# A change to a kernel

A Trainium2 kernel in Tile. Each change is traced through the code before it is run; then its result is given, and at the end why.

## The inputs

From the reference program:

~~~python
D_MODEL = 2048
BATCH = 1
SEQ = 128
DEPTH = 2
DEC_BATCH = 1
DEC_SEQ = 128
PAST_LEN = 128
GRID_W = 64
HEAD_DIM = 128
NA_HEADS = 4
GQA_Q_HEADS = 8
GQA_KV_HEADS = 2
GQA_GROUP = GQA_Q_HEADS // GQA_KV_HEADS
DIFF_HEADS = 4
DIFF_QK_DIM = HEAD_DIM // 2
NA_KH = 8
NA_KW = 16
NA_QC = NA_KW
NA_CB = 2 * NA_KW
Q_BLOCK = 128
D_FF = 4 * D_MODEL
ROPE_THETA = 10000.0
EPS = 1e-6
N_MOD = 6
NEG_BIG = -1e30
NA_W = NA_HEADS * HEAD_DIM
GQA_QW = GQA_Q_HEADS * HEAD_DIM
GQA_KVW = GQA_KV_HEADS * HEAD_DIM
DIFF_W = DIFF_HEADS * HEAD_DIM
D_IN = 3 * NA_W + GQA_QW + 2 * GQA_KVW + 3 * DIFF_W
D_MIX = NA_W + GQA_QW + DIFF_W
IN_SPLITS = (NA_W, 2 * NA_W, 3 * NA_W,
             3 * NA_W + GQA_QW,
             3 * NA_W + GQA_QW + GQA_KVW,
             3 * NA_W + GQA_QW + 2 * GQA_KVW,
             3 * NA_W + GQA_QW + 2 * GQA_KVW + DIFF_W,
             3 * NA_W + GQA_QW + 2 * GQA_KVW + 2 * DIFF_W)
kernel_name = "hybrid_diffusion_prefix_trunk_step"
~~~

The reference program's inputs, by name, type and shape:

~~~text
x_prompt: float32 [1, 128, 2048]
x_sample: float32 [1, 128, 2048]
c: float32 [1, 2048]
cache_na_k: float32 [1, 2, 128, 4, 128]
cache_na_v: float32 [1, 2, 128, 4, 128]
cache_gqa_k: float32 [1, 2, 128, 2, 128]
cache_gqa_v: float32 [1, 2, 128, 2, 128]
cache_diff_k: float32 [1, 2, 128, 4, 128]
cache_diff_v: float32 [1, 2, 128, 4, 128]
c_ctx: float32 [2048]
w_ada: float32 [2, 2048, 12288]
b_ada: float32 [2, 12288]
norm_g: float32 [2, 4, 2048]
w_in: float32 [2, 2048, 4608]
w_out: float32 [2, 2048, 2048]
na_rpb: float32 [2, 4, 15, 31]
gqa_q_g: float32 [2, 128]
gqa_k_g: float32 [2, 128]
diff_lam: float32 [2, 4, 64]
diff_g: float32 [2, 128]
w_up: float32 [2, 2048, 8192]
w_down: float32 [2, 8192, 2048]
~~~

## The kernel

This version passes the check below. Parts that the changes do not touch are left out, as marked.

~~~python
import math
from contextlib import ExitStack
import numpy as np
import concourse.bass as bass
import concourse.tile as tile
from concourse import mybir
from concourse._compat import with_exitstack
F32 = mybir.dt.float32
F32R = mybir.dt.float32r
BF16 = mybir.dt.bfloat16
AF = mybir.ActivationFunctionType
ALU = mybir.AluOpType
AX = mybir.AxisListType
PSUM = bass.MemoryType.PSUM
DRAM = bass.MemoryType.DRAM
L = 2
D = 2048
P = 128
KT = D // P
EPS = 1e-6
NEG = -1e30
NRAW = 5
NW = 3
NTMP = 3
NB = 4
NB0, TAIL = 0, 3
DV0, DV1, NDV = 10, 112, 3
NACC = 4
N3, N2 = 8, 16
C_ID, C_SEL, C_GC, C_GS, C_DC, C_DS, C_MK, C_LO, C_SV, C_END = 0, 128, 160, 288, 416, 480, 544, 608, 609, 865
def _consts():
    c = np.zeros((P, C_END), np.float32)
    c[:, C_ID:C_ID + P] = np.eye(P, dtype=np.float32)
    for g in range(4):
        for v in range(2):
            c[32 * g + v, C_SEL + v] = c[32 * g + v, C_SEL + 2 + v] = 1.0
            for r in (v, 2 + v):
                c[32 * g + r, C_SV + P * v:C_SV + P * (v + 1)] = 1.0
            c[32 * g + 2 + v, C_LO] = -1.0
    t = np.arange(P)
    for half, co, so in ((32, C_GC, C_GS), (16, C_DC, C_DS)):
        inv = (np.float32(10000.0) ** (-np.arange(half, dtype=np.float32) / np.float32(half))).astype(np.float32)
        for ab, pos in enumerate((t // 64, t % 64)):
            ang = (pos.astype(np.float32)[:, None] * inv[None, :]).astype(np.float32)
            cs, sn = np.cos(ang).astype(np.float32), np.sin(ang).astype(np.float32)
            o = 2 * half * ab
            c[:, co + o:co + o + half] = cs
            c[:, co + o + half:co + o + 2 * half] = cs
            c[:, so + o:so + o + half] = -sn
            c[:, so + o + half:so + o + 2 * half] = sn
    qc = (t % 64)[:, None]
    kc = np.arange(64)[None, :]
    ws = np.clip(qc - 8, 0, 48)
    c[:, C_MK:C_MK + 64] = np.where((kc >= ws) & (kc < ws + 16), np.float32(0.0), np.float32(NEG))
    return c
@with_exitstack
def trunk(ctx: ExitStack, tc: tile.TileContext, I, O):
    nc = tc.nc
    pe, act, dve, pool = nc.tensor, nc.scalar, nc.vector, nc.gpsimd
    const = ctx.enter_context(tc.tile_pool(name="const", bufs=1))
    wp = ctx.enter_context(tc.tile_pool(name="wp", bufs=1))
    sp = ctx.enter_context(tc.tile_pool(name="sp", bufs=1))
    ps = ctx.enter_context(tc.tile_pool(name="ps", bufs=1, space=PSUM))
    dp = ctx.enter_context(tc.tile_pool(name="dp", bufs=1, space=DRAM))
    def sb(shape, tag, bufs=1, dt=F32):
        return sp.tile(shape, dt, tag=tag, bufs=bufs, name=tag)
    def psm():
        return ps.tile([P, 512], F32, tag="m", bufs=7 - NACC, name="m")
    cs = const.tile([P, C_SV], F32, name="cs")
    ident = cs[:, C_ID:C_ID + P]
    sv = const.tile([P, 2 * P], F32R, name="sv")
    x = [None, None]
    xd = [I["xp"], I["xs"]]
    sT = const.tile([P, KT, 32], F32, name="sT")
    baT = const.tile([P, L, 96], F32, name="baT")
    ngT = const.tile([P, L, 4, KT], F32, name="ngT")
    hf = const.tile([P, 8], F32, name="hf")
    mods = [[const.tile([P, KT, 2], F32, name=f"mod{l}_{i}") for i in range(4)] for l in range(L)]
    biasB = const.tile([P, 4, P], F32, name="biasB")
    bcs = const.tile([P, 3, P], F32, name="bcs")
    lam = const.tile([P, 1], F32, name="lam")
    ssA = [const.tile([P, 2, 4], F32, name=f"ssA{i}") for i in range(2)]
    st1 = const.tile([P, 8], F32, name="st1")
    def rstd(out, ss, n, width):
        dve.tensor_scalar(out, ss, 1.0 / n, EPS, ALU.mult, ALU.add)
        pool.tensor_tensor(out, out, hf[:, 0:width], ALU.pow)
    def tr(out, in_):
        pe.transpose(out, in_, ident)
    def startup():
# ... lines 90 to 92 left out
        svf = sb([P, 512], "tmp", NTMP)
# ... lines 94 to 102 left out
    def ada_mm(l, sec, blk, kq, raw):
        if kq == 0:
            ada_live["ps"] = ps.tile([P, 512], F32, tag="ada", bufs=1, name="ada")
        pa = ada_live["ps"]
        for g in range(4):
            pe.matmul(pa[32 * g:32 * g + 32, :], sT[:, 4 * kq + g, :], raw[:, g * 512:(g + 1) * 512],
                      start=(kq == 0), stop=(kq == 3), tile_position=(0, 32 * g))
        if kq == 3:
            pt = sb([P, 512], "pt")
            act.activation(pt, pa, AF.Copy)
            fast.append(ada_post(l, sec, blk, pt))
    gcs = {}
    def ada_post(l, sec, blk, pt):
        if sec in (2, 5):
            w = 0 if sec == 2 else 1
            if blk == 0:
                gb = sb([P, 512], "gb")
                gg = sb([P, 512], "gg")
                nc.sync.dma_start(gb, I["gb"][l, w])
                nc.sync.dma_start(gg, I["gg"][l, w])
                gcs[(l, w)] = (sb([P, 512], "gc", dt=F32R), gb, gg)
            gc, gb, gg = gcs[(l, w)]
            yield
            m = psm()
            r = slice(32 * blk, 32 * blk + 32)
            pe.matmul(m[r, :], cs[:, C_SEL:C_SEL + 32], pt, start=True, stop=True, tile_position=(0, 32 * blk))
            yield
            t, h = sb([P, 512], "tmp", NTMP), sb([P, 512], "tmp", NTMP, F32R)
            dve.tensor_tensor(t[r, :], m[r, :], gb[r, :], ALU.add)
            dve.tensor_tensor(t[r, :], t[r, :], gg[r, :], ALU.mult)
            act.activation(h[r, :], t[r, :], AF.Copy)
            dve.scalar_tensor_tensor(gc[r, :], h[r, :].bitcast(F32), cs[r, C_LO:C_LO + 1], t[r, :], ALU.mult, ALU.add)
        else:
            yield
            m = psm()
            for j in range(4):
                tr(m[:, j * P:(j + 1) * P], pt[:, j * P:(j + 1) * P])
            yield
            red = st1[:, 0:8].rearrange("p (j v) -> p j v", v=2)
            dve.tensor_reduce(red, m.rearrange("p (j g c) -> p j c g", g=4, c=32)[:, :, 0:2, :], AX.X, ALU.add)
            mod_fin(l, sec, blk, red)
    def mod_fin(l, sec, blk, red):
        w = 0 if sec < 3 else 1
        is_sc = sec in (1, 4)
        dst = mods[l][2 * w + (0 if is_sc else 1)]
        k0 = 4 * blk
        for v in range(2):
            b = baT[:, l, 16 * sec + k0:16 * sec + k0 + 4]
            o = dst[:, k0:k0 + 4, v]
            if is_sc:
                dve.scalar_tensor_tensor(o, red[:, :, v], 1.0, b, ALU.add, ALU.add)
                dve.tensor_tensor(o, o, ngT[:, l, 2 * w, k0:k0 + 4], ALU.mult)
            else:
                dve.tensor_tensor(o, red[:, :, v], b, ALU.add)
    sB = [None, None]
    dv_live = {}
    def load_sb():
        for v in range(2):
            sB[v] = sb([P, D], "stg", 4)
            nc.sync.dma_start(sB[v], I["crow"][v:v + 1, :].to_broadcast([P, D]))
        for v in range(2):
            act.activation(sB[v], sB[v], AF.Silu)
    def dv_mul(l, sec, blk, j, raw, release):
        if j == 0:
            dv_live["a"] = sb([P, 4, 2, 2], "aacc", 2)
        a = dv_live["a"]
        for v in range(2):
            for h in range(2):
                c = slice(h * 1024, (h + 1) * 1024)
                o = raw[:, c] if v else sb([P, 1024], "tmp", NTMP, BF16)
                dve.scalar_tensor_tensor(o, raw[:, c], 1.0, sB[v][:, c], ALU.mult, ALU.mult,
                                         accum_out=a[:, j, v, h:h + 1])
                if v and h:
                    release()
                yield
        if j == 3:
            red = st1[:, 0:8].rearrange("p (j v) -> p j v", v=2)
            dve.tensor_reduce(red, a, AX.X, ALU.add)
            if sec in (2, 5):
                yield from gate_fin(l, sec, blk, red)
            else:
                mod_fin(l, sec, blk, red)
    def gate_fin(l, sec, blk, red):
        w = 0 if sec == 2 else 1
        gt = sb([P, 4, 32], "ck")
        dve.memset(gt, 0.0)
        k0 = 4 * blk
        for v in range(2):
            dve.tensor_tensor(gt[:, :, v], red[:, :, v], baT[:, l, 16 * sec + k0:16 * sec + k0 + 4], ALU.add)
            dve.tensor_tensor(gt[:, :, v], gt[:, :, v], ngT[:, l, 2 * w + 1, k0:k0 + 4], ALU.mult)
        dve.tensor_copy(gt[:, :, 2:4], gt[:, :, 0:2])
        if blk == 0:
            gcs[(l, w)] = (sb([P, 512], "gc", dt=F32R),)
        gc = gcs[(l, w)][0]
        yield
        m = psm()
        r = slice(32 * blk, 32 * blk + 32)
        for j in range(4):
            pe.matmul(m[r, j * P:(j + 1) * P], gt[:, j, :], ident, start=True, stop=True,
                      tile_position=(0, 32 * blk))
        yield
        h = sb([P, 512], "tmp", NTMP, F32R)
        act.activation(h[r, :], m[r, :], AF.Copy)
        dve.scalar_tensor_tensor(gc[r, :], h[r, :].bitcast(F32), cs[r, C_LO:C_LO + 1], m[r, :], ALU.mult, ALU.add)
    XT = [None] * 4
    xr = [None, None]
    nt = [None]
    def new_xt():
        for f in range(4):
            XT[f] = sb([P, 4, 2, 256], f"XT{f}", dt=F32R)
    def make_xt(l, w, f):
        scl, sh = mods[l][2 * w], mods[l][2 * w + 1]
        c = slice(512 * f, 512 * f + 512)
        for s in range(2):
            r = xr[s][:, s:s + 1]
            xn, t = nt[0][:, 2 * s], nt[0][:, 2 * s + 1]
            if s == 0:
                dve.tensor_scalar(xn, x[s][:, c], r, None, ALU.mult)
            else:
                act.activation(xn, x[s][:, c], AF.Copy, scale=r)
            m = psm()
            for j in range(4):
                k = 4 * f + j
                tr(m[:, j * P:(j + 1) * P], xn[:, j * P:(j + 1) * P])
            step = 2 if f == 0 else 4
            for j in range(4):
                k = 4 * f + j
                jc = slice(j * P, (j + 1) * P)
                if s == 0:
                    dve.tensor_scalar(t[:, jc], m[:, jc], scl[:, k, s:s + 1], sh[:, k, s:s + 1], ALU.mult, ALU.add)
                else:
                    act.activation(t[:, jc], m[:, jc], AF.Identity, bias=sh[:, k, s:s + 1], scale=scl[:, k, s:s + 1])
                if (j + 1) % step == 0:
                    j0 = j + 1 - step
                    tv = t[:, j0 * P:(j + 1) * P].rearrange("p (j q) -> p j q", j=step)
                    hi = XT[f][:, j0:j + 1, 0, s * P:(s + 1) * P]
                    act.activation(hi, tv, AF.Copy)
                    dve.tensor_tensor(XT[f][:, j0:j + 1, 1, s * P:(s + 1) * P], tv, hi.bitcast(F32), ALU.subtract)
    def pre_norm_first():
        nt[0] = sb([P, 4, 512], "big", 5)
        for s in range(2):
            x[s] = sb([P, D], "big", 5)
            nc.sync.dma_start(x[s], xd[s])
        for s in range(2):
            r = st2()
            ss2 = st2()
            for n in range(4):
                j = sb([P, 512], "tmp", NTMP)
                act.activation(j, x[s][:, 512 * n:512 * n + 512], AF.Square, accum_out=ss2[:, n:n + 1])
            dve.tensor_reduce(r[:, s:s + 1], ss2[:, 0:4], AX.X, ALU.add)
            rstd(r[:, s:s + 1], r[:, s:s + 1], D, 1)
            xr[s] = r
    def st2():
        return sb([P, 8], "st2", 8)
    def gate_bc(l, w, s, n):
        m = psm()
        gc = gcs[(l, w)][0]
        r = slice(32 * n, 32 * n + 32)
        pe.matmul(m, sv[r, P * s:P * (s + 1)], gc[r, :], start=True, stop=True,
                  tile_position=(32 * n, 0))
        return m
    def store_x():
        for s in range(2):
            xd[s] = dp.tile([P, D], F32, tag="xd", bufs=4, name="xd")
            nc.sync.dma_start(xd[s], x[s])
    def load_x():
        for s in range(2):
            x[s] = sb([P, D], "stg", 4)
            nc.sync.dma_start(x[s], xd[s])
    def residual(rows, ss, last):
        if not last:
            nt[0] = sb([P, 4, 512], "big", 5)
        for s in range(2):
            r = st2()
            dve.tensor_reduce(r[:, 0:1], ss[:, s, :], AX.X, ALU.add)
            rstd(r[:, 0:1], r[:, 0:1], D, 1)
            ss2 = st2()
            for n in range(4):
                c = slice(n * 512, (n + 1) * 512)
                dve.scalar_tensor_tensor(x[s][:, c], rows[s][:, c], r[:, 0:1], x[s][:, c], ALU.mult, ALU.add)
                if last:
                    nc.sync.dma_start(O["yp" if s == 0 else "ys"][:, c], x[s][:, c])
                else:
                    act.activation(rows[s][:, c], x[s][:, c], AF.Square, accum_out=ss2[:, n:n + 1])
            if not last:
                xr[s] = st2()
                dve.tensor_reduce(xr[s][:, s:s + 1], ss2[:, 0:4], AX.X, ALU.add)
                rstd(xr[s][:, s:s + 1], xr[s][:, s:s + 1], D, 1)
    class Group:
        def __init__(self, ntile, nk, lhs, done, seg=None):
            self.n, self.nk, self.lhs, self.done = ntile, nk, lhs, done
            self.seg = nk if seg is None else seg
            self.acc = None
            self.cnt = 0
        def run(self, steps):
            if self.acc is None:
                self.acc = [[ps.tile([P, 512], F32, tag="acc", bufs=NACC, name="acc") for _ in range(self.n)]
                            for _ in range(2)]
            q, i0 = divmod(self.cnt, self.seg)
            end = i0 + len(steps) == self.seg
            for s in range(2):
                for n in range(self.n):
                    a = self.acc[s][n]
                    for i, (kt, wh, wl) in enumerate(steps):
                        first, last = i0 + i == 0, i0 + i == self.seg - 1
                        c = slice(n * 512, (n + 1) * 512)
                        xh, xl = self.lhs(kt, s, 0), self.lhs(kt, s, 1)
                        pe.matmul(a, xh, wh[:, c], start=first, stop=False)
                        pe.matmul(a, xh, wl[:, c], start=False, stop=False)
                        pe.matmul(a, xl, wh[:, c], start=False, stop=last)
                    if end:
                        self.done(s, n, a, q)
            self.cnt += len(steps)
            if end:
                self.acc = None
        def left(self):
            return self.seg - self.cnt % self.seg
    class UpGroup:
        def __init__(self, done):
            self.done = done
            self.acc = None
            self.cnt = 0
        n = 1
        def run(self, steps):
            if self.acc is None:
                self.acc = [ps.tile([P, 512], F32, tag="acc", bufs=NACC, name="acc") for _ in range(2)]
            end = self.cnt + len(steps) == KT
            for f in range(4):
                a = self.acc[f // 2][:, f % 2 * 256:f % 2 * 256 + 256]
                c = slice(f * P, (f + 1) * P)
                for i, (kt, wh, wl) in enumerate(steps):
                    first = f % 2 == 0 and self.cnt + i == 0
                    last = f % 2 == 1 and self.cnt + i == KT - 1
                    xh, xl = XT[kt // 4][:, kt % 4, 0, :], XT[kt // 4][:, kt % 4, 1, :]
                    pe.matmul(a, wh[:, c], xh, start=first, stop=False)
                    pe.matmul(a, wh[:, c], xl, start=False, stop=False)
                    pe.matmul(a, wl[:, c], xh, start=False, stop=last)
                if end and f % 2:
                    self.done(f // 2, self.acc[f // 2])
            self.cnt += len(steps)
        def left(self):
            return KT - self.cnt
    def lhs_of(tiles, base=0):
        def f(kt, s, p):
            k = kt - base
            return tiles[k // 4][:, k % 4, p, s * P:(s + 1) * P]
# ... lines 349 to 353 left out
        t = sb([P, 512], "tmp", NTMP)
        u = sb([P, 512], "tmp", NTMP)
# ... lines 356 to 368 left out
            j = sb([P, 512], "tmp", NTMP)
# ... lines 370 to 386 left out
        act.activation(dst, mv, AF.Copy, scale=1.0 if scale is None else scale)
    def load_cache(nm, l, w):
        t = sb([P, 512], "ck" if nm.endswith("k") else "cv")
# ... lines 390 to 399 left out
        wk = sb([P, 2, 4, 256], "big", 5)
# ... lines 401 to 453 left out
        ck = load_cache("c_gqa_k", l, 256)
        cv = load_cache("c_gqa_v", l, 256)
# ... lines 456 to 483 left out
        ck = load_cache("c_na_k", l, 512)
        cv = load_cache("c_na_v", l, 512)
# ... lines 486 to 509 left out
    def diff(l, stq, stkv, oT):
        ck = load_cache("c_diff_k", l, 512)
        cv = load_cache("c_diff_v", l, 512)
# ... lines 513 to 526 left out
        for s in range(2):
# ... lines 528 to 531 left out
            wk = sb([P, 2, 4, 256], "big", 5)
# ... lines 533 to 585 left out
            o = sb([P, 512], "tmp", NTMP)
# ... lines 587 to 590 left out
            o = sb([P, 512], "tmp", NTMP)
# ... lines 592 to 596 left out
            for h in range(4):
                tr(m[:, h * P:(h + 1) * P], o[:, h * P:(h + 1) * P])
            yield
            split_out(oT[3], s, m)
    def layer_consts(l):
        li = 0.8 - 0.6 * math.exp(-0.3 * l)
        for i, nm in enumerate(("qg", "kg", "dg")):
            nc.sync.dma_start(bcs[:, i, :], I[nm][l:l + 1, :].to_broadcast([P, P]))
        dve.tensor_scalar(bcs[:, 2, :], bcs[:, 2, :], 1.0 - li, None, ALU.mult)
        tg = ("big", 5) if l == 0 else ("stg", 4)
        lf = sb([P, 512], *tg)
        nc.sync.dma_start(lf[:, 0:256], I["lam"][l:l + 1, :].to_broadcast([P, 256]))
        lv = lf[:, 0:256].rearrange("p (a b d) -> p a b d", a=2, b=2)
        pv = lf[:, 256:384].rearrange("p (a d) -> p a d", a=2)
        dve.tensor_tensor(pv, lv[:, :, 0, :], lv[:, :, 1, :], ALU.mult)
        r = st2()
        dve.tensor_reduce(r[:, 0:2], pv, AX.X, ALU.add)
        act.activation(r[:, 0:2], r[:, 0:2], AF.Exp)
        dve.tensor_tensor(lam, r[:, 0:1], r[:, 1:2], ALU.subtract)
        dve.tensor_scalar(lam, lam, li, None, ALU.add)
        rz = lf[0:12, 384:511]
        dve.memset(rz, 0.0)
        nc.sync.dma_start(rz[:, 48:79], I["rpb"][l])
        sc = dp.tile([12, 64, 127], F32, tag="rpbz", bufs=1, name="rpbz")
        nc.sync.dma_start(sc, rz.unsqueeze(1).to_broadcast([12, 64, 127]))
        for rq in range(2):
            for rk in range(2):
                row = rk - rq + 1
                b0 = sc[row:row + 1, 0, 63:127]
                src = bass.AP(tensor=b0.tensor, offset=b0.offset, ap=[[126, 64], [3 * 64 * 127, 4], [1, 64]])
                nc.sync.dma_start(biasB[rq * 64:(rq + 1) * 64, :, rk * 64:(rk + 1) * 64], src)
        bv = biasB.rearrange("p h (r c) -> p (h r) c", r=2)
        dve.tensor_tensor(bv, bv, cs[:, C_MK:C_MK + 64].unsqueeze(1).to_broadcast([P, 8, 64]), ALU.add)
    items = []
    fast, slow, dvq = [], [], []
    def step_list(lst, n):
        for _ in range(n):
            if not lst:
                return
            try:
                next(lst[0])
            except StopIteration:
                lst.pop(0)
    def drain(g):
        while g in slow or g in fast:
            step_list(fast, 1)
            step_list(slow, 1)
    def call(fn):
        items.append(("call", fn))
    def ada_items(l, secblks):
        return [("ada", I["w_ada"][l, sec * 4 + blk, kq], (l, sec, blk, kq)) for sec, blk in secblks for kq in range(4)]
    def dv_items(l, w):
        blocks = modblocks(0) + modblocks(1) + gateblocks(1)
        return [("dv", I["w_adaT"][blocks.index(b), j], (l, *b, j)) for b in w for j in range(4)]
    def modblocks(w):
        return [(3 * w + i, f) for f in range(4) for i in range(2)]
    def gateblocks(w):
        return [(3 * w + 2, b) for b in range(4)]
    def ahead(ada):
        held = []
        def load():
            for i, it in enumerate(ada):
                t = sb([P, 2048], f"XT{i}")
                nc.sync.dma_start(t, it[1])
                held.append(t)
        def use():
            for t, it in zip(held, ada):
                ada_mm(*it[2], t)
                step_list(fast, 1)
        return load, use
    def weave(trunk_items, fill, tail=0):
        nf = len(fill) - tail
        nt = sum(1 for i in trunk_items if i[0] == "t")
        t = used = 0
        for it in trunk_items:
            items.append(it)
            if it[0] == "t":
                t += 1
                while used < nf and used * nt < t * nf:
                    items.append(fill[used])
                    used += 1
        items.extend(fill[used:])
    def tchunks(src, base, n, grp, kts_of, pre=None):
        out = []
        for c in range(n):
            kts = kts_of(c)
            h = len(kts) // 2
            out.append(("t", src[base + c], grp, (kts[:h], kts[h:]), pre if pre is None else pre(kts)))
        return out
    for l in range(L):
        S = {}
        def stg_done(key, ntile, after=None, S=S, nseg=4 if l == 0 else 1):
            def f(s, n, a, q):
                if key not in S:
                    S[key] = sb([P, 2, ntile, 512], "stg", 4)
                o = S[key][:, s, n, :]
                if q == 0:
                    act.activation(o, a, AF.Copy)
                else:
                    dve.tensor_tensor(o, o, a, ALU.add)
                if s == 1 and n == ntile - 1 and q == nseg - 1 and after is not None:
                    after()
            return f
# ... lines 700 to 713 left out
        wi = I["w_in"][l]
        call(new_xt)
        call(begin)
        after = {"34": None, "56": start_gqa, "78": start_diff, "01": None}
        gr = [Group(2, KT, xl, stg_done(key, 2, after[key]), 4 if l == 0 else None) for key in after]
        cG = [tchunks(wi, 8 * i, 8, g, k2) for i, g in enumerate(gr)]
        g2 = Group(1, KT, xl, stg_done("2", 1, start_na, nseg=1))
        c2 = tchunks(wi, 32, 4, g2, k4)
        mb = modblocks(1)[NDV + 1:] if l else modblocks(1)
        fill = ada_items(l, gateblocks(0) + mb)
        if l == 0:
            items.insert(0, ("call", startup))
            a0 = ada_items(l, [(0, 0), (1, 0)])
            items.extend(a0[:3])
            call(pre_norm_first)
            items.extend(a0[3:])
            for f in range(4):
                call(lambda f=f: (drain_fast(), make_xt(0, 0, f)))
                ch = [c for cg in cG for c in cg[2 * f:2 * f + 2]]
                if f == 1:
                    call(lambda l=l: layer_consts(l))
                if f < 3:
                    weave(ch, ada_items(l, [(0, f + 1), (1, f + 1)]))
                else:
                    weave(ch, fill[:N3])
            weave(c2, fill[N3:N2])
            rest, fill = [], fill[N2:]
        else:
            for f in range(4):
                call(lambda f=f: make_xt(1, 0, f))
            cG[0].insert(3, ("call", store_x))
            rest = [c for cg in cG for c in cg] + c2
        def o_lhs(S=S):
            return lambda kt, s, p: S["oT"][kt // 4][:, kt % 4, p, s * P:(s + 1) * P]
        def need(kts, S=S):
            g = "g_na" if kts[0] < 4 else ("g_gqa" if kts[0] < 12 else "g_diff")
            return lambda: drain(S[g])
        def wout_done(nh, S=S, l=l):
            def f(s, n, a, _):
                drain_fast()
                if "rows" not in S:
                    S["rows"] = [sb([P, D], "stg", 4) for _ in range(2)]
                nt = 2 * nh + n
                c = slice(nt * 512, (nt + 1) * 512)
                j = sb([P, 512], "tmp", NTMP)
                act.activation(j, a, AF.Square, accum_out=ssA[0][:, s, nt:nt + 1])
                m = gate_bc(l, 0, s, nt)
                act.activation(S["rows"][s][:, c], a, AF.Copy)
                dve.tensor_tensor(S["rows"][s][:, c], S["rows"][s][:, c], m, ALU.mult)
                if (nt, s) == (1, 1):
                    load_x()
            return f
        ko = lambda c: [(2 * c + 4) % KT, (2 * c + 5) % KT]
        pre, fill = fill[-4:], fill[:-4]
        load, use = ahead(pre)
        for nh in range(2):
            rest += tchunks(I["w_out"][l], 8 * nh, 8, Group(2, KT, o_lhs(), wout_done(nh)), ko, need)
            if nh == 0:
                rest.append(("call", load))
        weave(rest, fill, TAIL)
        def after_attn(S=S, l=l, use=use):
            use()
            drain_fast()
            new_xt()
            residual(S["rows"], ssA[0], False)
        call(after_attn)
        for f in range(4):
            call(lambda f=f, l=l: make_xt(l, 1, f))
        fill = ada_items(l, gateblocks(1))
        if l + 1 < L:
            items.extend(fill[:NB0])
            fill = fill[NB0:]
        M = {"a": [None] * 16}
        def up_done(g, M=M):
            def f(i, a):
                if i == 0:
                    M["a"][g] = sb([P, 4, 2, 256], "big", 5, F32R)
                A = M["a"][g]
                t = sb([P, 512], "tmp", NTMP)
                act.activation(t, a, AF.Relu)
                act.activation(t, t, AF.Square)
                hi = A[:, 2 * i:2 * i + 2, 0, :]
                tv = t.rearrange("p (f q) -> p f q", f=2)
                act.activation(hi, tv, AF.Copy)
                dve.tensor_tensor(A[:, 2 * i:2 * i + 2, 1, :], tv, hi.bitcast(F32), ALU.subtract)
            return f
        def down_done(q, nh, M=M, l=l):
            def f(s, n, a, _):
                if "rows" not in M:
                    M["rows"] = [sb([P, D], "stg", 4) for _ in range(2)]
                nt = 2 * nh + n
                c = slice(nt * 512, (nt + 1) * 512)
                rw = M["rows"][s]
                if q == 0:
                    act.activation(rw[:, c], a, AF.Copy)
                else:
                    dve.tensor_tensor(rw[:, c], rw[:, c], a, ALU.add)
                if (q, nt, s) == (3, 1, 1):
                    load_x()
                if q == 3:
                    drain_fast()
                    j = sb([P, 512], "tmp", NTMP)
                    act.activation(j, rw[:, c], AF.Square, accum_out=ssA[1][:, s, nt:nt + 1])
                    m = gate_bc(l, 1, s, nt)
                    dve.tensor_tensor(rw[:, c], rw[:, c], m, ALU.mult)
            return f
        if l + 1 < L:
            load, use = ahead(ada_items(1, modblocks(1)[NDV:NDV + 1]))
        rest = []
        for q in range(4):
            for g in range(4):
                rest += tchunks(I["w_up"][l], 4 * (4 * q + g), 4, UpGroup(up_done(4 * q + g)), k4)
                if q == g == 0:
                    rest.insert(3, ("call", store_x))
            for nh in range(2):
                al = lambda kt, s, p, M=M, q=q: M["a"][4 * q + kt // 4][:, kt % 4, p, s * P:(s + 1) * P]
                rest += tchunks(I["w_down"][l], 16 * q + 8 * nh, 8, Group(2, KT, al, down_done(q, nh)), k2)
            if q == 3 and l + 1 < L:
                rest.insert(-8, ("call", load))
        if l + 1 < L:
            dv = dv_items(l + 1, modblocks(0) + modblocks(1)[:NDV])
            n, d = len(fill), len(dv)
            fill = [x for i in range(d) for x in dv[i:i + 1] + fill[i * n // d:(i + 1) * n // d]]
            rest.insert(DV0 - 4, ("call", load_sb))
            weave(rest[:DV0], [])
            weave(rest[DV0:DV1], fill)
            call(lambda: drain_dv())
            call(lambda l=l: layer_consts(l + 1))
            items.extend(rest[DV1:])
        else:
            rest.insert(DV0 - 4, ("call", load_sb))
            weave(rest[:DV0], [])
            weave(rest[DV0:DV1], dv_items(l, gateblocks(1)))
            call(lambda: drain_dv())
            items.extend(rest[DV1:])
        def after_mlp(M=M, l=l, use=use):
            if l + 1 < L:
                use()
            drain_fast()
            residual(M["rows"], ssA[1], l == L - 1)
        call(after_mlp)
    def drain_dv():
        while dvq:
            step_list(dvq, 1)
    def drain_fast():
        while fast:
            step_list(fast, 1)
    chunks = [it for it in items if it[0] != "call"]
    raws = {}
    state = {"dma": 0, "live": 0, "split": 0}
    subs = [(i, j) for i, it in enumerate(chunks) if it[0] == "t" for j in range(2)]
    sub_no = {}
    for k, v in enumerate(subs):
        sub_no[v] = k
    splits = {}
    def issue():
        while state["dma"] < len(chunks) and state["live"] < NRAW:
            i = state["dma"]
            r = wp.tile([P, 2048], F32, tag="raw", bufs=NRAW, name="raw")
            nc.sync.dma_start(r, chunks[i][1])
            raws[i] = r
            state["dma"] += 1
            state["live"] += 1
    def split_to(k):
        while state["split"] <= min(k, len(subs) - 1):
# ... lines 879 to 882 left out
            wh = wp.tile([P, 1024], F32R, tag="wh", bufs=NW, name="wh")
            wl = wp.tile([P, 1024], F32R, tag="wl", bufs=NW, name="wl")
# ... lines 885 to 893 left out
    for it in items:
# ... lines 895 to 898 left out
        if it[0] == "ada":
            l, sec, blk, kq = it[2]
            r = raws.pop(ci)
            ada_mm(l, sec, blk, kq, r)
            state["live"] -= 1
            issue()
            step_list(fast, 1)
        elif it[0] == "dv":
            def release():
                state["live"] -= 1
                issue()
            dvq.append(dv_mul(*it[2], raws.pop(ci), release))
        else:
            if it[4] is not None:
                it[4]()
            g, ksub = it[2], it[3]
            w = 512 * g.n
            whole = g.left() == 2 * len(ksub[0])
            steps = []
            for j in range(2):
                split_to(sub_no[(ci, j)] + NW - 1)
                wh, wl = splits.pop((ci, j))
                steps += [(kt, wh[:, i * w:(i + 1) * w], wl[:, i * w:(i + 1) * w]) for i, kt in enumerate(ksub[j])]
                if not whole:
                    g.run(steps)
                    steps = []
                elif j == 1:
                    g.run(steps)
                step_list(fast, 1)
                step_list(slow, 2)
                step_list(dvq, 1 + (len(dvq) > 1))
        ci += 1
    drain_fast()
def _f(a):
    return np.ascontiguousarray(a)
def _layout(v):
    g = {}
    g["consts"] = _consts()
    g["xp"] = _f(v["x_prompt"].reshape(P, D))
    g["xs"] = _f(v["x_sample"].reshape(P, D))
    g["cT"] = _f(np.stack([v["c_ctx"].reshape(KT, P).T, v["c"].reshape(KT, P).T], 1))
    ba, ng = v["b_ada"], v["norm_g"]
    g["baT"] = _f(ba.reshape(L, 96, P).transpose(2, 0, 1))
    g["ngT"] = _f(ng.reshape(L, 4, KT, P).transpose(3, 0, 1, 2))
    gb = np.zeros((L, 2, 4, 32, 512), np.float32)
    gg = np.zeros((L, 2, 4, 32, 512), np.float32)
    for w in range(2):
        for r in range(4):
            gb[:, w, :, r] = ba.reshape(L, 6, 4, 512)[:, 2 + 3 * w]
            gg[:, w, :, r] = ng.reshape(L, 4, 4, 512)[:, 1 + 2 * w]
    g["gb"], g["gg"] = gb.reshape(L, 2, P, 512), gg.reshape(L, 2, P, 512)
    g["qg"], g["kg"], g["dg"] = _f(v["gqa_q_g"]), _f(v["gqa_k_g"]), _f(v["diff_g"])
    g["lam"] = _f(v["diff_lam"].reshape(L, 256))
    g["rpb"] = _f(v["na_rpb"][:, :, 6:9, :].reshape(L, 12, 31))
    for a, b in (("c_na_k", "cache_na_k"), ("c_na_v", "cache_na_v"), ("c_gqa_k", "cache_gqa_k"),
                 ("c_gqa_v", "cache_gqa_v"), ("c_diff_k", "cache_diff_k"), ("c_diff_v", "cache_diff_v")):
        g[a] = _f(v[b].reshape(L, P, -1))
    def tiles(w, kt):
        l, k, n = w.shape
        return w.reshape(l, k // (P * kt), kt, P, n).transpose(0, 1, 3, 2, 4).reshape(l, k // (P * kt), P, kt * n)
    wa = v["w_ada"].reshape(L, 4, 4, P, 24, 512).transpose(0, 4, 1, 3, 2, 5)
    g["w_ada"] = _f(wa.reshape(L, 24, 4, P, 2048))
    wt = v["w_ada"][1].reshape(D, 2, 3, 4, 4, P).transpose(1, 3, 2, 4, 5, 0)
    g["w_adaT"] = _f(np.concatenate([wt[:, :, :2].reshape(16, 4, P, D), wt[1, :, 2].reshape(4, 4, P, D)]))
    g["crow"] = _f(np.stack([v["c_ctx"].reshape(D), v["c"].reshape(D)]))
    wi = v["w_in"]
    g["w_in"] = _f(np.concatenate(
        [tiles(wi[:, :, o:o + 1024], 2) for o in (1536, 2560, 3584, 0)] + [tiles(wi[:, :, 1024:1536], 4)], 1))
    wo = np.concatenate([v["w_out"][:, 512:], v["w_out"][:, :512]], 1)
    g["w_out"] = _f(np.concatenate([tiles(wo[:, :, o:o + 1024], 2) for o in (0, 1024)], 1))
    g["w_up"] = _f(np.concatenate([tiles(v["w_up"][:, :, o:o + 512], 4) for o in range(0, 8192, 512)], 1))
    g["w_down"] = _f(np.concatenate(
        [tiles(v["w_down"][:, k:k + 2048, o:o + 1024], 2) for k in range(0, 8192, 2048) for o in (0, 1024)], 1))
    return g
_OUTS = {"yp": (P, D), "ys": (P, D), "nk": (L, P, 512), "nv": (L, P, 512), "gk": (L, P, 256), "gv": (L, P, 256),
         "dk": (L, P, 512), "dv": (L, P, 512)}
def build(tc, I, O):
    trunk(tc, I, O)
def kernel(**inputs):
    import concourse.bacc as bacc
    from concourse.bass_utils import run_bass_kernel_spmd
    nc = bacc.Bacc("TRN2", target_bir_lowering=False, num_devices=1)
    arrays = {k + "_in": a for k, a in _layout({k: np.asarray(a) for k, a in inputs.items()}).items()}
    I = {k[:-3]: nc.dram_tensor(k, a.shape, mybir.dt.from_np(a.dtype), kind="ExternalInput").ap()
         for k, a in arrays.items()}
    O = {k: nc.dram_tensor(k + "_out", s, F32, kind="ExternalOutput").ap() for k, s in _OUTS.items()}
    with tile.TileContext(nc) as tc:
        build(tc, I, O)
    r = run_bass_kernel_spmd(nc, [arrays], core_ids=[0]).results[0]
    o = {k: r[k + "_out"] for k in _OUTS}
    kv = [o[k].reshape(1, L, P, -1, 128) for k in ("nk", "nv", "gk", "gv", "dk", "dv")]
    return (o["yp"].reshape(1, P, D), o["ys"].reshape(1, P, D)) + tuple(kv)
~~~

## The check

Each version is built for the chip and then run in the instruction-level simulator with its race detector on. The run must end, and the outputs must be finite and agree with the reference within bounds. A version can fail by a data race, a semaphore race, a deadlock, NaN or inf, wrong values, a read of memory that it has not written, or a refusal by the build. The simulator fills memory that was never written with NaN and refuses most reads of bytes that still belong to an earlier tile. Tile gives a tile its slot at its first write; tiles of one tag take their slots in the order in which the code first writes them, while other ready work may be reordered; a deadlock over slots is found when the kernel is built.

## Change 1, to the kernel above

~~~diff
--- before.py
+++ after.py
@@ -7,7 +7,7 @@
 from concourse._compat import with_exitstack
 F32 = mybir.dt.float32
 F32R = mybir.dt.float32r
-BF16 = mybir.dt.bfloat16
+FP8 = mybir.dt.float8e5
 AF = mybir.ActivationFunctionType
 ALU = mybir.AluOpType
 AX = mybir.AxisListType
@@ -23,17 +23,19 @@
 NW = 3
 NTMP = 3
 NB = 4
-NB0, TAIL = 0, 3
-DV0, DV1, NDV = 10, 112, 3
 NACC = 4
-N3, N2 = 8, 16
-C_ID, C_SEL, C_GC, C_GS, C_DC, C_DS, C_MK, C_LO, C_SV, C_END = 0, 128, 160, 288, 416, 480, 544, 608, 609, 865
+TAIL = 4
+G_A, G_M = [(2, b) for b in range(4)], [(5, b) for b in range(4)]
+M_A = [(i, f) for f in range(4) for i in range(2)]
+M_M = [(3 + i, f) for f in range(4) for i in range(2)]
+DV_BLOCKS = [G_A + M_M[:2] + G_M, M_A + M_M[:4] + G_A[:3] + G_M]
+PE_BLOCKS = [M_A + M_M[2:], M_M[4:] + G_A[3:]]
+C_ID, C_GC, C_GS, C_DC, C_DS, C_MK, C_LO, C_SV, C_END = 0, 128, 256, 384, 448, 512, 576, 577, 833
 def _consts():
     c = np.zeros((P, C_END), np.float32)
     c[:, C_ID:C_ID + P] = np.eye(P, dtype=np.float32)
     for g in range(4):
         for v in range(2):
-            c[32 * g + v, C_SEL + v] = c[32 * g + v, C_SEL + 2 + v] = 1.0
             for r in (v, 2 + v):
                 c[32 * g + r, C_SV + P * v:C_SV + P * (v + 1)] = 1.0
             c[32 * g + 2 + v, C_LO] = -1.0
@@ -113,33 +115,16 @@
             fast.append(ada_post(l, sec, blk, pt))
     gcs = {}
     def ada_post(l, sec, blk, pt):
+        yield
+        m = psm()
+        for j in range(4):
+            tr(m[:, j * P:(j + 1) * P], pt[:, j * P:(j + 1) * P])
+        yield
+        red = st1[:, 0:8].rearrange("p (j v) -> p j v", v=2)
+        dve.tensor_reduce(red, m.rearrange("p (j g c) -> p j c g", g=4, c=32)[:, :, 0:2, :], AX.X, ALU.add)
         if sec in (2, 5):
-            w = 0 if sec == 2 else 1
-            if blk == 0:
-                gb = sb([P, 512], "gb")
-                gg = sb([P, 512], "gg")
-                nc.sync.dma_start(gb, I["gb"][l, w])
-                nc.sync.dma_start(gg, I["gg"][l, w])
-                gcs[(l, w)] = (sb([P, 512], "gc", dt=F32R), gb, gg)
-            gc, gb, gg = gcs[(l, w)]
-            yield
-            m = psm()
-            r = slice(32 * blk, 32 * blk + 32)
-            pe.matmul(m[r, :], cs[:, C_SEL:C_SEL + 32], pt, start=True, stop=True, tile_position=(0, 32 * blk))
-            yield
-            t, h = sb([P, 512], "tmp", NTMP), sb([P, 512], "tmp", NTMP, F32R)
-            dve.tensor_tensor(t[r, :], m[r, :], gb[r, :], ALU.add)
-            dve.tensor_tensor(t[r, :], t[r, :], gg[r, :], ALU.mult)
-            act.activation(h[r, :], t[r, :], AF.Copy)
-            dve.scalar_tensor_tensor(gc[r, :], h[r, :].bitcast(F32), cs[r, C_LO:C_LO + 1], t[r, :], ALU.mult, ALU.add)
+            yield from gate_fin(l, sec, blk, red)
         else:
-            yield
-            m = psm()
-            for j in range(4):
-                tr(m[:, j * P:(j + 1) * P], pt[:, j * P:(j + 1) * P])
-            yield
-            red = st1[:, 0:8].rearrange("p (j v) -> p j v", v=2)
-            dve.tensor_reduce(red, m.rearrange("p (j g c) -> p j c g", g=4, c=32)[:, :, 0:2, :], AX.X, ALU.add)
             mod_fin(l, sec, blk, red)
     def mod_fin(l, sec, blk, red):
         w = 0 if sec < 3 else 1
@@ -154,46 +139,41 @@
                 dve.tensor_tensor(o, o, ngT[:, l, 2 * w, k0:k0 + 4], ALU.mult)
             else:
                 dve.tensor_tensor(o, red[:, :, v], b, ALU.add)
-    sB = [None, None]
+    sB = [const.tile([P, D], F32, name=f"sB{v}") for v in range(2)]
     dv_live = {}
     def load_sb():
         for v in range(2):
-            sB[v] = sb([P, D], "stg", 4)
             nc.sync.dma_start(sB[v], I["crow"][v:v + 1, :].to_broadcast([P, D]))
         for v in range(2):
             act.activation(sB[v], sB[v], AF.Silu)
     def dv_mul(l, sec, blk, j, raw, release):
         if j == 0:
-            dv_live["a"] = sb([P, 4, 2, 2], "aacc", 2)
+            dv_live["a"] = sb([P, 4, 2], "aacc", 2)
         a = dv_live["a"]
         for v in range(2):
-            for h in range(2):
-                c = slice(h * 1024, (h + 1) * 1024)
-                o = raw[:, c] if v else sb([P, 1024], "tmp", NTMP, BF16)
-                dve.scalar_tensor_tensor(o, raw[:, c], 1.0, sB[v][:, c], ALU.mult, ALU.mult,
-                                         accum_out=a[:, j, v, h:h + 1])
-                if v and h:
-                    release()
-                yield
+            o = raw if v else sb([P, D], "junk", 1, FP8)
+            dve.scalar_tensor_tensor(o, raw, 1.0, sB[v], ALU.mult, ALU.mult, accum_out=a[:, j, v:v + 1],
+                                     saturate=None if v else False)
+            if v:
+                release()
+            yield
         if j == 3:
-            red = st1[:, 0:8].rearrange("p (j v) -> p j v", v=2)
-            dve.tensor_reduce(red, a, AX.X, ALU.add)
             if sec in (2, 5):
-                yield from gate_fin(l, sec, blk, red)
+                yield from gate_fin(l, sec, blk, a)
             else:
-                mod_fin(l, sec, blk, red)
+                mod_fin(l, sec, blk, a)
     def gate_fin(l, sec, blk, red):
         w = 0 if sec == 2 else 1
-        gt = sb([P, 4, 32], "ck")
+        gt = sb([P, 4, 32], "gt")
         dve.memset(gt, 0.0)
         k0 = 4 * blk
         for v in range(2):
             dve.tensor_tensor(gt[:, :, v], red[:, :, v], baT[:, l, 16 * sec + k0:16 * sec + k0 + 4], ALU.add)
             dve.tensor_tensor(gt[:, :, v], gt[:, :, v], ngT[:, l, 2 * w + 1, k0:k0 + 4], ALU.mult)
         dve.tensor_copy(gt[:, :, 2:4], gt[:, :, 0:2])
-        if blk == 0:
-            gcs[(l, w)] = (sb([P, 512], "gc", dt=F32R),)
-        gc = gcs[(l, w)][0]
+        if (l, w) not in gcs:
+            gcs[(l, w)] = sb([P, 512], "gc", dt=F32R)
+        gc = gcs[(l, w)]
         yield
         m = psm()
         r = slice(32 * blk, 32 * blk + 32)
@@ -256,7 +236,7 @@
         return sb([P, 8], "st2", 8)
     def gate_bc(l, w, s, n):
         m = psm()
-        gc = gcs[(l, w)][0]
+        gc = gcs[(l, w)]
         r = slice(32 * n, 32 * n + 32)
         pe.matmul(m, sv[r, P * s:P * (s + 1)], gc[r, :], start=True, stop=True,
                   tile_position=(32 * n, 0))
@@ -603,8 +583,7 @@
         for i, nm in enumerate(("qg", "kg", "dg")):
             nc.sync.dma_start(bcs[:, i, :], I[nm][l:l + 1, :].to_broadcast([P, P]))
         dve.tensor_scalar(bcs[:, 2, :], bcs[:, 2, :], 1.0 - li, None, ALU.mult)
-        tg = ("big", 5) if l == 0 else ("stg", 4)
-        lf = sb([P, 512], *tg)
+        lf = sb([P, 512], "cv")
         nc.sync.dma_start(lf[:, 0:256], I["lam"][l:l + 1, :].to_broadcast([P, 256]))
         lv = lf[:, 0:256].rearrange("p (a b d) -> p a b d", a=2, b=2)
         pv = lf[:, 256:384].rearrange("p (a d) -> p a d", a=2)
@@ -643,15 +622,10 @@
             step_list(slow, 1)
     def call(fn):
         items.append(("call", fn))
-    def ada_items(l, secblks):
-        return [("ada", I["w_ada"][l, sec * 4 + blk, kq], (l, sec, blk, kq)) for sec, blk in secblks for kq in range(4)]
-    def dv_items(l, w):
-        blocks = modblocks(0) + modblocks(1) + gateblocks(1)
-        return [("dv", I["w_adaT"][blocks.index(b), j], (l, *b, j)) for b in w for j in range(4)]
-    def modblocks(w):
-        return [(3 * w + i, f) for f in range(4) for i in range(2)]
-    def gateblocks(w):
-        return [(3 * w + 2, b) for b in range(4)]
+    def ada_items(l, blocks):
+        return [("ada", I["w_ada"][_pe_no(l, b), kq], (l, *b, kq)) for b in blocks for kq in range(4)]
+    def dv_items(l, blocks):
+        return [("dv", I["w_adaT"][_dv_no(l, b), j], (l, *b, j)) for b in blocks for j in range(4)]
     def ahead(ada):
         held = []
         def load():
@@ -664,18 +638,22 @@
                 ada_mm(*it[2], t)
                 step_list(fast, 1)
         return load, use
-    def weave(trunk_items, fill, tail=0):
-        nf = len(fill) - tail
+    def weave(trunk_items, fill, dv=(), tail=0):
         nt = sum(1 for i in trunk_items if i[0] == "t")
-        t = used = 0
+        nf = (len(fill) - tail) // 2 * 2
+        t = used = done = 0
         for it in trunk_items:
             items.append(it)
             if it[0] == "t":
                 t += 1
-                while used < nf and used * nt < t * nf:
-                    items.append(fill[used])
-                    used += 1
+                while used < nf and (used + 1) * nt < t * nf:
+                    items.extend(fill[used:used + 2])
+                    used += 2
+                while done < len(dv) and done * nt < t * len(dv):
+                    items.append(dv[done])
+                    done += 1
         items.extend(fill[used:])
+        items.extend(dv[done:])
     def tchunks(src, base, n, grp, kts_of, pre=None):
         out = []
         for c in range(n):
@@ -719,30 +697,35 @@
         cG = [tchunks(wi, 8 * i, 8, g, k2) for i, g in enumerate(gr)]
         g2 = Group(1, KT, xl, stg_done("2", 1, start_na, nseg=1))
         c2 = tchunks(wi, 32, 4, g2, k4)
-        mb = modblocks(1)[NDV + 1:] if l else modblocks(1)
-        fill = ada_items(l, gateblocks(0) + mb)
         if l == 0:
             items.insert(0, ("call", startup))
-            a0 = ada_items(l, [(0, 0), (1, 0)])
+            fill = ada_items(0, M_M[2:])
+            dv = dv_items(0, G_A + M_M[:2])
+            a0 = ada_items(0, M_A[:2])
             items.extend(a0[:3])
             call(pre_norm_first)
             items.extend(a0[3:])
             for f in range(4):
                 call(lambda f=f: (drain_fast(), make_xt(0, 0, f)))
                 ch = [c for cg in cG for c in cg[2 * f:2 * f + 2]]
+                if f == 0:
+                    ch.insert(4, ("call", load_sb))
                 if f == 1:
                     call(lambda l=l: layer_consts(l))
                 if f < 3:
-                    weave(ch, ada_items(l, [(0, f + 1), (1, f + 1)]))
+                    weave(ch, ada_items(0, M_A[2 * f + 2:2 * f + 4]), dv[:3] if f else ())
+                    dv = dv[3:] if f else dv
                 else:
-                    weave(ch, fill[:N3])
-            weave(c2, fill[N3:N2])
-            rest, fill = [], fill[N2:]
+                    weave(ch, fill[:4], dv[:6])
+            weave(c2, fill[4:6], dv[6:10])
+            rest, fill, dv = [], fill[6:], dv[10:]
         else:
             for f in range(4):
                 call(lambda f=f: make_xt(1, 0, f))
             cG[0].insert(3, ("call", store_x))
             rest = [c for cg in cG for c in cg] + c2
+            fill = ada_items(1, G_A[3:] + M_M[5:])
+            dv = dv_items(1, G_A[:3])
         def o_lhs(S=S):
             return lambda kt, s, p: S["oT"][kt // 4][:, kt % 4, p, s * P:(s + 1) * P]
         def need(kts, S=S):
@@ -770,19 +753,16 @@
             rest += tchunks(I["w_out"][l], 8 * nh, 8, Group(2, KT, o_lhs(), wout_done(nh)), ko, need)
             if nh == 0:
                 rest.append(("call", load))
-        weave(rest, fill, TAIL)
+        weave(rest, fill, dv, TAIL)
         def after_attn(S=S, l=l, use=use):
             use()
+            drain_dv()
             drain_fast()
             new_xt()
             residual(S["rows"], ssA[0], False)
         call(after_attn)
         for f in range(4):
             call(lambda f=f, l=l: make_xt(l, 1, f))
-        fill = ada_items(l, gateblocks(1))
-        if l + 1 < L:
-            items.extend(fill[:NB0])
-            fill = fill[NB0:]
         M = {"a": [None] * 16}
         def up_done(g, M=M):
             def f(i, a):
@@ -808,8 +788,6 @@
                     act.activation(rw[:, c], a, AF.Copy)
                 else:
                     dve.tensor_tensor(rw[:, c], rw[:, c], a, ALU.add)
-                if (q, nt, s) == (3, 1, 1):
-                    load_x()
                 if q == 3:
                     drain_fast()
                     j = sb([P, 512], "tmp", NTMP)
@@ -818,34 +796,29 @@
                     dve.tensor_tensor(rw[:, c], rw[:, c], m, ALU.mult)
             return f
         if l + 1 < L:
-            load, use = ahead(ada_items(1, modblocks(1)[NDV:NDV + 1]))
+            load, use = ahead(ada_items(1, M_M[4:5]))
         rest = []
         for q in range(4):
             for g in range(4):
                 rest += tchunks(I["w_up"][l], 4 * (4 * q + g), 4, UpGroup(up_done(4 * q + g)), k4)
-                if q == g == 0:
-                    rest.insert(3, ("call", store_x))
             for nh in range(2):
                 al = lambda kt, s, p, M=M, q=q: M["a"][4 * q + kt // 4][:, kt % 4, p, s * P:(s + 1) * P]
                 rest += tchunks(I["w_down"][l], 16 * q + 8 * nh, 8, Group(2, KT, al, down_done(q, nh)), k2)
             if q == 3 and l + 1 < L:
                 rest.insert(-8, ("call", load))
         if l + 1 < L:
-            dv = dv_items(l + 1, modblocks(0) + modblocks(1)[:NDV])
-            n, d = len(fill), len(dv)
-            fill = [x for i in range(d) for x in dv[i:i + 1] + fill[i * n // d:(i + 1) * n // d]]
-            rest.insert(DV0 - 4, ("call", load_sb))
-            weave(rest[:DV0], [])
-            weave(rest[DV0:DV1], fill)
+            g, m = dv_items(0, G_M), dv_items(1, M_A + M_M[:4])
+            dv = [x for i in range(16) for x in m[3 * i:3 * i + 3] + g[i:i + 1]]
+            weave(rest[:2], [])
+            weave(rest[2:118], [], dv)
             call(lambda: drain_dv())
             call(lambda l=l: layer_consts(l + 1))
-            items.extend(rest[DV1:])
+            items.extend(rest[118:])
         else:
-            rest.insert(DV0 - 4, ("call", load_sb))
-            weave(rest[:DV0], [])
-            weave(rest[DV0:DV1], dv_items(l, gateblocks(1)))
+            weave(rest[:2], [])
+            weave(rest[2:100], [], dv_items(1, G_M))
             call(lambda: drain_dv())
-            items.extend(rest[DV1:])
+            items.extend(rest[100:])
         def after_mlp(M=M, l=l, use=use):
             if l + 1 < L:
                 use()
@@ -860,7 +833,7 @@
             step_list(fast, 1)
     chunks = [it for it in items if it[0] != "call"]
     raws = {}
-    state = {"dma": 0, "live": 0, "split": 0}
+    state = {"dma": 0, "live": 0, "split": 0, "credit": 0.0}
     subs = [(i, j) for i, it in enumerate(chunks) if it[0] == "t" for j in range(2)]
     sub_no = {}
     for k, v in enumerate(subs):
@@ -908,6 +881,8 @@
                 state["live"] -= 1
                 issue()
             dvq.append(dv_mul(*it[2], raws.pop(ci), release))
+            while len(dvq) > 2:
+                step_list(dvq, 1)
         else:
             if it[4] is not None:
                 it[4]()
@@ -926,9 +901,16 @@
                     g.run(steps)
                 step_list(fast, 1)
                 step_list(slow, 2)
-                step_list(dvq, 1 + (len(dvq) > 1))
+                state["credit"] += 0.5 + 0.5 * (len(dvq) > 1)
+                if state["credit"] >= 1.0:
+                    step_list(dvq, 1)
+                    state["credit"] -= 1.0
         ci += 1
     drain_fast()
+def _pe_no(l, b):
+    return PE_BLOCKS[l].index(b) + l * len(PE_BLOCKS[0])
+def _dv_no(l, b):
+    return DV_BLOCKS[l].index(b) + l * len(DV_BLOCKS[0])
 def _f(a):
     return np.ascontiguousarray(a)
 def _layout(v):
@@ -940,13 +922,6 @@
     ba, ng = v["b_ada"], v["norm_g"]
     g["baT"] = _f(ba.reshape(L, 96, P).transpose(2, 0, 1))
     g["ngT"] = _f(ng.reshape(L, 4, KT, P).transpose(3, 0, 1, 2))
-    gb = np.zeros((L, 2, 4, 32, 512), np.float32)
-    gg = np.zeros((L, 2, 4, 32, 512), np.float32)
-    for w in range(2):
-        for r in range(4):
-            gb[:, w, :, r] = ba.reshape(L, 6, 4, 512)[:, 2 + 3 * w]
-            gg[:, w, :, r] = ng.reshape(L, 4, 4, 512)[:, 1 + 2 * w]
-    g["gb"], g["gg"] = gb.reshape(L, 2, P, 512), gg.reshape(L, 2, P, 512)
     g["qg"], g["kg"], g["dg"] = _f(v["gqa_q_g"]), _f(v["gqa_k_g"]), _f(v["diff_g"])
     g["lam"] = _f(v["diff_lam"].reshape(L, 256))
     g["rpb"] = _f(v["na_rpb"][:, :, 6:9, :].reshape(L, 12, 31))
@@ -956,10 +931,10 @@
     def tiles(w, kt):
         l, k, n = w.shape
         return w.reshape(l, k // (P * kt), kt, P, n).transpose(0, 1, 3, 2, 4).reshape(l, k // (P * kt), P, kt * n)
-    wa = v["w_ada"].reshape(L, 4, 4, P, 24, 512).transpose(0, 4, 1, 3, 2, 5)
-    g["w_ada"] = _f(wa.reshape(L, 24, 4, P, 2048))
-    wt = v["w_ada"][1].reshape(D, 2, 3, 4, 4, P).transpose(1, 3, 2, 4, 5, 0)
-    g["w_adaT"] = _f(np.concatenate([wt[:, :, :2].reshape(16, 4, P, D), wt[1, :, 2].reshape(4, 4, P, D)]))
+    wa = v["w_ada"].reshape(L, 4, 4, P, 6, 4, 512).transpose(0, 4, 5, 1, 3, 2, 6)
+    g["w_ada"] = _f(np.stack([wa[l][b].reshape(4, P, 2048) for l in range(L) for b in PE_BLOCKS[l]]))
+    wt = v["w_ada"].reshape(L, D, 6, 4, 4, P).transpose(0, 2, 3, 4, 5, 1)
+    g["w_adaT"] = _f(np.stack([wt[l][b] for l in range(L) for b in DV_BLOCKS[l]]))
     g["crow"] = _f(np.stack([v["c_ctx"].reshape(D), v["c"].reshape(D)]))
     wi = v["w_in"]
     g["w_in"] = _f(np.concatenate(
@@ -977,7 +952,7 @@
 def kernel(**inputs):
     import concourse.bacc as bacc
     from concourse.bass_utils import run_bass_kernel_spmd
-    nc = bacc.Bacc("TRN2", target_bir_lowering=False, num_devices=1)
+    nc = bacc.Bacc("TRN2", target_bir_lowering=False, num_devices=1, dynamic_dma_scratch_size=1024)
     arrays = {k + "_in": a for k, a in _layout({k: np.asarray(a) for k, a in inputs.items()}).items()}
     I = {k[:-3]: nc.dram_tensor(k, a.shape, mybir.dt.from_np(a.dtype), kind="ExternalInput").ap()
          for k, a in arrays.items()}
~~~

### Trace

1. The diff in order.
 - Constants: `BF16` becomes `FP8`. `C_SEL` goes and later columns shift by 32. Block tables `DV_BLOCKS` and `PE_BLOCKS` are added.
 - `ada_post`: all sections transpose and reduce; gates go on to `gate_fin`. Tags `gb` and `gg` disappear.
 - `sB` moves from tag `stg` to two const tiles.
 - `dv_mul`: full 2048-wide operations, junk output in tag `junk` as FP8, `aacc` is [P,4,2].
 - `gate_fin`: tag `gt` replaces `ck`; `gc` is made when its key is absent.
 - `layer_consts`: `lf` moves to tag `cv`.
 - `weave` takes a `dv` list; the layer plans move the gates of section 2 mostly to the vector path.
 - The MLP loses its `store_x` and `load_x`; `after_attn` gains `drain_dv()`.
 - The main loop: `dvq` is capped at 2 and stepped by `credit`.
 - The host layout follows the block tables, and the DMA scratch becomes 1024.

2. Constant columns. ID 0–128, GC 128–256, GS 256–384, DC 384–448, DS 448–512, MK 512–576, LO 576, SV 577–833. The sv part is 256 wide, so 577+256=833=`C_END`. `cs` is `[P, C_SV]`, which still includes LO. Startup is partly left out, so its slice of the constants is not seen.

3. Space. Added: `sB` 16384 bytes, `junk` 2048, `gt` 512, in all 18944. Removed: `gb` and `gg` 4096, `cs` 128, and a little from `aacc`. The growth is about 14.7 thousand bytes. The scratch is 16 KiB per partition by the Trainium skill's SBUF page, and `dynamic_dma_scratch_size=1024` gives back 15360. The sum does not grow.

4. Is the FP8 output legal, and does it spoil the sum? `o` is junk and nobody reads it; `accum_out` is F32 and SBUF-resident. In the second pass `o = raw` is in place at equal addresses and F32. The Vector engine computes in fp32 by the Trainium skill's VectorE page. The accumulator is then read as `a[:, :, v]`, shape [P,4], matching `baT[..., k0:k0+4]`. No fault is visible here.

5. Does `x` survive the MLP without `store_x`? `load_x` in `wout_done` gives `x` two `stg` slots. `S["rows"]` has two, and is last read in `residual`. `M["rows"]` then takes two: 2+2=4 slots. `sB` no longer needs any. In layer 1 `cG[0].insert(3, ("call", store_x))` frees `x` before the attention stages need more than two. That closes.

6. Host order. `_dv_no(0,(5,0))` is 6, and layer 1 starts at `len(DV_BLOCKS[0])`=10; `np.stack` walks layers and blocks in the same order. `w_adaT[b]` has axes (j, P, D) after the transpose to (l, sec, blk, j, p, k). `w_ada[l][b]` reshapes (kq, p, g, 512). Both agree with their readers.

7. When are the layer 0 gates ready? `dv` starts with 16 gate items: 3 at f=1, 3 at f=2, 6 at f=3, 4 in `c2`. All 16 are queued before the 16 w_out chunks. At most two items remain, at most 3+5 steps, and the first `wout_done` comes 8 chunks (16 sub-steps) later. Two queued items raise credit by 1.0 per sub-step, and the cap forces more. Row 96–128 is wanted later still. Closed for layer 0.

8. When are the layer 1 gates ready? `fill = ada_items(1, G_A[3:] + M_M[5:])` puts (2,3) on the PE. `dv = dv_items(1, G_A[:3])` has 12 items, block (2,2) being items 8 to 11. `rest` has 32+4 input chunks and 16 w_out chunks, so `nt`=52; calls are not counted.
 Item `done` is placed after the first chunk t with `done*52 < 12*t`: item 0 at t=1, item 1 at 5, item 6 at 27, item 7 at 31, item 8 at 35, item 9 at 40, item 10 at 44, item 11 at 48 (572<576).

9. How many steps does each take? An ordinary item needs three `next` calls: pass v=0, pass v=1, then StopIteration. A gate's j=3 item needs five: v=0; v=1; the reduction's follow-up to `gate_fin`'s first yield (memset and adds into `gt`); the matmuls into `m` up to the second yield; the writes of `h` and `gc`.
 Credit is `0.5 + 0.5 * (len(dvq) > 1)` per sub-step. With one item queued that is one step per chunk, and credit spent on an empty queue is lost.
 Item 7 runs in chunks 32–36, ahead of the first w_out finish at t=44, so gates 0 and 1 are ready. Item 9 ends in chunk 43 at the latest, item 10 in chunk 47. The queue is empty when item 11 comes after chunk 48.

10. Item 11 by hand. Chunk 49: v=0. Chunk 50: v=1. Chunk 51: `gt` filled. Chunk 52: matmuls into `m`. The fifth step, the only one that writes `gc[64:96]`, falls after chunk 52.
 In chunk 52 `left()` is 2, equal to `2 * len(ksub[0])`, so `g.run(steps)` runs at j=1, with at most the j=0 step ahead of it. That run calls `done` for s=0, n=0, hence `wout_done` with nt=2.

11. Does anything between force the queue? `wout_done` calls `drain_fast()`, which empties `fast` only. `need` calls `drain`, which steps `fast` and `slow`. The cap `while len(dvq) > 2` is not met with a single item. The four tail `ada` items step `fast` only. The new `drain_dv()` stands in `after_attn`, after `wout_done` has already run. The left-out starters belong to earlier chunks.
 So `gate_bc(1, 0, 0, 2)` emits `pe.matmul(m, sv[r, ...], gc[r, :], ...)` with r=64:96 before any write of those rows. The tile for key (1,0) exists, with rows 0–64 and 96–128 written, so Python raises no KeyError.

12. What do those bytes hold? Tag `gc` has one slot. The tile of key (0,1) wrote rows 64–96 there in layer 0's MLP, and the new tile has not overwritten them. The read comes before the write in code order, so Tile can at most order the later write behind it. No schedule supplies the right data.

13. `gt` has one slot and two possible users in layer 1, the PE path's (2,3) and the vector path. A second memset waits for the first's matmuls on PE, which do not depend on it; no cycle shows. `lf` in `cv` is last read by layer 1's start before the next cache load writes the slot, so order by tag holds.

14. Weighing. The layer 1 read of `gc[64:96]` is certain, because emission order is fixed by the lists and credit. Nothing met earlier is visibly wrong. The simulator is expected to refuse a read of bytes that still belong to the earlier `gc` tile. Wrong gate values would be the outcome only if that refusal did not apply.

Verdict before the run: it reads memory that it has not written, or goes out of bounds (chance of passing: 6 in 100).

### Result

The version read memory that it had not written, or went out of bounds.

~~~text
RuntimeError: Attempt to read data for sbuf tensor aacc_4267 (id: 617) accessed memory that's potentially conflicting with
  - aacc_3184 (line 68, id: 494)
~~~

## Trying a fix

The message: a read of `aacc_4267` (id 617) touches bytes still owned by the earlier `aacc_3184` (line 68, id 494). In layer 0's MLP the new list `m[3 * i:3 * i + 3] + g[i:i + 1]` queues m0, m1, m2, g0, m3. `dv_live` has one key, so g0 (j=0) replaces the block of m0 to m2. Then m3 writes column 3 of the new tile and `mod_fin` reads all four; columns 1 and 2 were never written. A repair needs one accumulator per block, keyed by (l, sec, blk), keeping the interleaving. One gate block spans three mod blocks, so three slots suffice even when they rotate. Steps 10 to 12 hold too: layer 1 reads `gc[64:96]` before its write; `wout_done` must drain `dvq` first.

~~~diff
--- before.py
+++ after.py
@@ -149,6 +149,6 @@
     def dv_mul(l, sec, blk, j, raw, release):
         if j == 0:
-            dv_live["a"] = sb([P, 4, 2], "aacc", 2)
-        a = dv_live["a"]
+            dv_live[(l, sec, blk)] = sb([P, 4, 2], "aacc", 3)
+        a = dv_live[(l, sec, blk)]
         for v in range(2):
             o = raw if v else sb([P, D], "junk", 1, FP8)
@@ -735,4 +735,5 @@
             def f(s, n, a, _):
                 drain_fast()
+                drain_dv()
                 if "rows" not in S:
                     S["rows"] = [sb([P, D], "stg", 4) for _ in range(2)]
~~~

Each block now collects its own four columns, whatever stands between its items, and all queued layer 1 gate work is emitted before `gate_bc` reads it. The third `aacc` slot adds 32 bytes, still below the 128 bytes of the old two. The new drain issues raw loads inside `g.run` and takes an `m` slot, with `fast` already empty, so a slot deadlock looks unlikely. Left-out lines and the untested values of later stages remain the risk. Chance of passing: 85 in 100.

The patched version passed the check.

The run confirms that the keyed accumulators with three slots and the drain together pass; the patched version was not run on a chip. It cures both faults by the code, but no run tested either hunk alone, and none showed the `gc` read. "A repair needs one accumulator per block, keyed by (l, sec, blk)" is too strong in its key: one key for the mod items and another for the gate items would also do, because within each of the two lists the blocks run one after another. "must drain `dvq` first" is too strong as well: placing the gate items earlier would also do. The drain gives up some spreading, also in layer 0, where the pending mod items are not needed by `gate_bc`.

## Why change 1 failed

The deciding rule is in the code: each item's sums, one per j and v, must go to its own block's tile. Before the change one key was safe, because blocks ran one after another, and the `ada` items that came between use `ada_live`.

The second rule is also the code's: `gate_bc` may be emitted only after the last step of that block's `gate_fin`. Before the change layer 1's section 2 gates were `ada` items, whose posts sit in `fast`, and `drain_fast()` in `wout_done` finished those. Moving three of them to `dvq` took them out of its reach.

By the code a chip would be harmed as well: block (0, 0) takes the gate's sums for j=0 and stale ones for j=1 and 2, and later g1 overwrites m5's j=1.

The trace in hindsight. The outcome was reached by a wrong cause: `aacc` was refused, not `gc`. Step 14 decided it.

False: step 4, "No fault is visible here": the tile read there mixes two blocks. Step 14, "Nothing met earlier is visibly wrong": m3's read in layer 0's MLP comes earlier; and "bytes that still belong to the earlier `gc` tile": the message names two `aacc` tiles. The interleaved list was never run by hand.

Steps 8 to 12 recount correctly: item 11 comes after chunk 48, and its fifth step after chunk 52. The failing run did not reach that second fault. The patched version lacks it, because `drain_dv()` in `wout_done` emits what is left of item 11's five steps before `gate_bc`.

Step 2 says itself that startup's slice of the constants is not seen; the message does not touch it.

To carry over. When a change interleaves work items of several blocks, write out the first few items in order and check that every item finds its own block's accumulator under the name that it looks up. Here one `dv_live` key was sound only while blocks ran one at a time. When work moves to another queue, check that each reader is still emitted after that work, either because the work is queued early enough or because a drain before the reader empties that queue.
